# A change to a kernel

A Trainium2 kernel in Tile. Each change is traced through the code before it is run; then its result is given, and at the end why.

## The inputs

From the reference program:

~~~python
D_MODEL = 1024
BATCH = 1
SEQ = 2048
DEPTH = 1
N_MIXERS = 2
NORM_EPS = 1e-6
GLA_HEADS = 4
GLA_DK = D_MODEL // 2
GLA_DV = D_MODEL
GLA_DK_HEAD = GLA_DK // GLA_HEADS
GLA_DV_HEAD = GLA_DV // GLA_HEADS
GLA_RANK = 16
GLA_TAU = 16.0
GLA_CHUNK = 64
GLA_IN = 2 * GLA_DK + GLA_DV + GLA_RANK + GLA_DV
DSW_HEADS = 16
DSW_HEAD_DIM = D_MODEL // DSW_HEADS
DSW_WIDTH = DSW_HEADS * DSW_HEAD_DIM
DSW_GROUPS = ((128, 1), (512, 4), (2048, 16))
N_GROUPS = len(DSW_GROUPS)
DSW_IN = N_GROUPS * 3 * DSW_WIDTH + DSW_WIDTH
REL_BUCKETS = 32
REL_MAX_DIST = 2048
D_MIX = D_MODEL
M_HEADS = 4
M_DH = 96
M_W = M_HEADS * M_DH
M_CHUNK = 64
M_CONV = 4
A_HEADS = 6
A_KV = 2
A_DH = 64
A_W = A_HEADS * A_DH
A_KVW = A_KV * A_DH
WINDOW = 128
S_HEADS = 4
S_DH = 64
S_W = S_HEADS * S_DH
S_BLOCK = 128
EPS = 1e-6
SPLITS = (M_W, M_W, M_HEADS, M_HEADS, M_W,
          A_W, A_KVW, A_KVW, A_W,
          S_W, S_W, S_W, S_W)
N_IN = int(sum(SPLITS))
_drawn_inputs = setup_inputs
def setup_inputs(seed=0):
    out = dict(first_inputs(seed))
    for name, value in second_inputs(seed + 1).items():
        if name != "x":
            out[name + "_2"] = value
    return out
def setup_inputs(seed=0):
    import zlib
    import numpy as np
    out = dict(_drawn_inputs(seed))
    spreads = {}
    factors = {'g_post_2': 4.102,
     'm_conv_b_2': 6.072,
     'm_b_i_2': 64.0,
     'm_b_f_2': 24.224,
     'm_norm_g_2': 5.266,
     'm_skip_2': 8.0,
     'a_sinks_2': 25.303}
    for name, (base, spread) in spreads.items():
        noise = np.random.default_rng([zlib.crc32(name.encode()), seed]).standard_normal(out[name].shape)
        drawn = base * np.exp(spread * noise) if base else spread * noise
        out[name] = __import__('jax').numpy.asarray(drawn.astype(out[name].dtype))
    for name, factor in factors.items():
        out[name] = (out[name] * factor).astype(out[name].dtype)
    return out
~~~

## The kernel

This version passes the check below. Parts that the changes do not touch are left out, as marked.

~~~python
from contextlib import ExitStack
import numpy as np
import concourse.bass as bass
import concourse.tile as tile
from concourse import mybir
F32 = mybir.dt.float32
F32R = mybir.dt.float32r
BF16 = mybir.dt.bfloat16
U8 = mybir.dt.uint8
AF = mybir.ActivationFunctionType
OP = mybir.AluOpType
AX = mybir.AxisListType
PSUM = bass.MemoryType.PSUM
DRAM = bass.MemoryType.DRAM
S = 2048
D = 1024
T = 256
NT = S // T
NK = D // 128
EPS = 1e-6
class K:
    def __init__(self, tc, I, O, ctx):
        self.tc, self.nc, self.I, self.O, self.ctx = tc, tc.nc, I, O, ctx
        nc = self.nc
        P = self.pool
# ... lines 26 to 29 left out
        dram = lambda n, s: self.dp.tile(s, F32, name=n)
# ... lines 31 to 38 left out
        io = cp.tile([128, 128], F32, name="io")
        nc.gpsimd.iota(io, pattern=[[1, 128]], base=0, channel_multiplier=-1,
                       allow_small_or_imprecise_dtypes=True)
        self.io = io
        self.ident = cp.tile([128, 128], F32, name="ident")
        nc.vector.tensor_scalar(self.ident, io, 0.0, None, op0=OP.is_equal)
        self.ones = cp.tile([128, 128], F32, name="ones")
        nc.vector.memset(self.ones, 1.0)
        self.epsc = cp.tile([128, 1], F32, name="epsc")
# ... lines 48 to 51 left out
    def pool(self, name, bufs, space=None):
        kw = {} if space is None else dict(space=space)
        if space is not DRAM:
            kw["reuse_waits"] = "tile"
        return self.ctx.enter_context(self.tc.tile_pool(name=name, bufs=bufs, **kw))
    def phase(self, ctx, name, halves=4, hf=1, **banks):
        tp = lambda n, **kw: ctx.enter_context(self.tc.tile_pool(name=n, reuse_waits="tile", **kw))
        self.banks = banks
        self.pp = tp("ps_" + name, bufs=1, space=PSUM)
        self.wp = tp("w_" + name, bufs=1)
        self.hp = tp("h_" + name, bufs=halves)
        self.hf = hf
        return tp("sb_" + name, bufs=2)
    def behind(self, ins, before):
        self.tc.add_manual_dep(ins, before.name, mybir.DependencyInfo(mybir.DependencyClass.NoSync,
                                                                      mybir.DependencyReason.DATA), reason="table")
    def table(self, name):
        self.tab = self.nc.scalar.preload_act_table_set(name).ins
        for i in self.acts:
            self.behind(self.tab, i)
        self.acts = []
    def act(self, out, src, func, **kw):
        i = self.nc.scalar.activation(out, src, func, **kw).ins
        self.behind(i, self.tab)
        self.acts.append(i)
    def ps(self, tag, shape):
        return self.pp.tile(shape, F32, name=tag, tag=tag, bufs=self.banks[tag])
    def split(self, hi, lo, src):
        nc = self.nc
        nc.gpsimd.tensor_scalar(hi, src, 1.0, 0.0, op0=OP.mult, op1=OP.add)
        nc.vector.tensor_tensor(lo, src, hi.bitcast(F32), op=OP.subtract)
    def weights(self, src, name, n=256):
        nc = self.nc
        hi = self.wp.tile([128, NK, n], F32R, name=name + "h")
        lo = self.wp.tile([128, NK, n], F32R, name=name + "l")
        for j in range(0, NK, 2):
            st = self.sp.tile([128, 2, n], F32, name="stage", tag="stage")
            nc.sync.dma_start(st, src[:, j:j + 2, :])
            self.split(hi[:, j:j + 2, :], lo[:, j:j + 2, :], st)
        return [hi[:, k, :] for k in range(NK)], [lo[:, k, :] for k in range(NK)]
    def load_h(self, src):
        h = self.hp.tile([128, NK, T], F32, name="hf", tag="hf", bufs=self.hf)
        self.nc.sync.dma_start(h, src)
        return self.split_h(h)
    def split_h(self, h):
        his, los = [], []
        for j in range(0, NK, 4):
            hi = self.hp.tile([128, 4, T], F32R, name="hh", tag="hh")
            lo = self.hp.tile([128, 4, T], F32R, name="hl", tag="hl")
            self.split(hi, lo, h[:, j:j + 4, :])
            his += [hi[:, i, :] for i in range(4)]
            los += [lo[:, i, :] for i in range(4)]
        return his, los
    def dense3(self, out, a, ca, b, cb):
        mm = self.nc.tensor.matmul
        (ah, al), (bh, bl) = a, b
        for k in range(NK):
            mm(out, ah[k][:, ca], bh[k][:, cb], start=(k == 0), stop=False)
            mm(out, ah[k][:, ca], bl[k][:, cb], start=False, stop=False)
            mm(out, al[k][:, ca], bh[k][:, cb], start=False, stop=(k == NK - 1))
    def rstd(self, out, ss, n):
        nc = self.nc
        self.act(out, ss, AF.Ln, bias=self.epsc, scale=1.0 / n)
        self.act(out, out, AF.Exp, scale=-0.5)
    def silu_col(self, src, n, name):
        nc = self.nc
        e = self.cp.tile([128, n], F32, name=name)
        self.act(e, src, AF.Exp, scale=-1.0)
        self.act(e, e, AF.Ln, bias=self.onec)
        self.act(e, e, AF.Exp, scale=-1.0)
        nc.vector.tensor_tensor(e, src, e, op=OP.mult)
        return e
    def matvec(self, pool, w, c, col0, n):
        nc = self.nc
        acc = pool.tile([128, n], F32, name="mvacc", tag="mvacc", bufs=1)
        for k in range(NK):
            wt = pool.tile([128, n], F32, name="mvw", tag="mvw", bufs=2)
            nc.sync.dma_start(wt, w[k * 128:(k + 1) * 128, col0:col0 + n])
            for j in range(0, n, 512):
                if k == 0:
                    nc.vector.tensor_scalar(acc[:, j:j + 512], wt[:, j:j + 512], c[:, 0:1], None, op0=OP.mult)
                else:
                    nc.vector.scalar_tensor_tensor(acc[:, j:j + 512], wt[:, j:j + 512], c[:, k:k + 1],
                                                   acc[:, j:j + 512], op0=OP.mult, op1=OP.add)
        return acc
    def mod_cols(self, pool, w, c, bias, g, name):
        nc, cp = self.nc, self.cp
        G = cp.tile([128, NK], F32, name=name + "G")
        B = cp.tile([128, NK], F32, name=name + "B")
        pt = self.ps("tr", [128, 2 * NK])
        for half in range(2):
            acc = self.matvec(pool, w, c, half * D, D)
            for j in range(NK):
                nc.tensor.matmul(pt[:, half * NK + j:half * NK + j + 1], acc[:, j * 128:(j + 1) * 128], self.onec,
                                 start=True, stop=True)
        nc.vector.tensor_tensor(B, pt[:, 0:NK], bias[:, 0:NK], op=OP.add)
        nc.vector.scalar_tensor_tensor(G, pt[:, NK:2 * NK], 1.0, bias[:, NK:2 * NK], op0=OP.add, op1=OP.add)
        nc.vector.tensor_tensor(G, G, g, op=OP.mult)
        return G, B
    def column_consts(self):
        nc, cp, I = self.nc, self.cp, self.I
        def load(key, n):
            t = cp.tile([128, n], F32, name="c_" + key)
            nc.sync.dma_start(t, I[key])
            return t
        self.load_const = load
    def make_h(self, h, xs, G, B):
        nc = self.nc
        for k in range(0, NK, 2):
            pt = self.ps("mm", [128, 2, T])
# ... lines 162 to 173 left out
    def x_tile(self, wk, i):
        nc = self.nc
        x = wk.tile([128, D], F32, name="xt", tag="xt", bufs=2)
        nc.sync.dma_start(x, self.I["x"][i * 128:(i + 1) * 128, :])
        sq = wk.tile([128, D], BF16, name="xsq", tag="xsq", bufs=1)
        ss = wk.tile([128, 1], F32, name="xss", tag="xss", bufs=2)
        nc.scalar.activation(sq, x, AF.Square, accum_out=ss)
        rs = wk.tile([128, 1], F32, name="xrs", tag="xrs", bufs=2)
        self.rstd(rs, ss, D)
        nc.vector.tensor_scalar(x, x, rs, None, op0=OP.mult)
        return x
    def gla_consts(self):
        nc, cp = self.nc, self.cp
        self.smask = cp.tile([128, 8, 64], F32, name="smask")
        nc.vector.memset(self.smask, 1.0)
        nc.vector.memset(self.smask[:, :, 0:1], 0.0)
        self.cmask = cp.tile([128, 128], U8, name="cmask")
        nc.vector.tensor_scalar(self.cmask, self.io, 0.0, None, op0=OP.is_ge)
        self.at = []
        for i in range(2):
            a = cp.tile([128, 4, 128], F32, name=f"at{i}")
            nc.gpsimd.memset(a, 0.0)
            self.at.append(a)
        self.gg = cp.tile([128, 2], F32, name="gg")
        nc.sync.dma_start(self.gg, self.I["gla_g"])
        self.wal = cp.tile([17, 512], F32, name="wal")
        nc.sync.dma_start(self.wal, self.I["w_alpha"])
    def gla_pass(self, p, first):
        nc, tc, I = self.nc, self.tc, self.I
        with ExitStack() as ctx:
# ... lines 204 to 211 left out
            ST = [None, None]
            for t in range(NT):
                if first:
                    h = self.hp.tile([128, NK, T], F32, name="hf", tag="hf", bufs=self.hf)
# ... lines 216 to 223 left out
    def late_mod(self, wk, j):
        nc, I = self.nc, self.I
        w, c, col = (I["ada_w"], self.ca, 2 * D + j * 512) if j < 2 else (I["mod2_w"], self.ca2, (j - 2) * 512)
        acc = self.matvec(wk, w, c, col, 512)
        if 2 <= j < 6:
            pt = self.ps("tr", [128, 4])
# ... lines 230 to 234 left out
            else:
                G = self.G2[:, i0:i0 + 4]
# ... lines 237 to 239 left out
        pt = self.ps("tr", [1, 512])
        nc.tensor.matmul(pt, self.onec, acc, start=True, stop=True)
        row = wk.tile([1, 512], F32, name="row", tag="row", bufs=1)
        src, dst = (I["gate_b1"], self.gate1) if j < 2 else (I["gate_b2"], self.gate2)
        cs = slice((j % 2) * 512, (j % 2) * 512 + 512)
        nc.sync.dma_start(row, src[0:1, cs])
        nc.vector.tensor_tensor(row, pt, row, op=OP.add)
        if j >= 2:
            gp = wk.tile([1, 512], F32, name="gp", tag="gp", bufs=1)
# ... lines 249 to 251 left out
    def gla_tile(self, wk, p, t, hs, wq, wk_, wv0, wv1, wr0, wr1, ST):
        nc = self.nc
        mm = nc.tensor.matmul
        all_t = slice(0, T)
        v = [wk.tile([128, 2, 256], F32, name="v", tag="v", bufs=3) for _ in range(2)]
        sil = [wk.tile([128, 2, 256], F32, name="sil", tag="sil", bufs=3) for _ in range(2)]
        glr = wk.tile([17, T], F32, name="glr", tag="glr")
        nc.gpsimd.memset(glr, 1.0)
        gs = wk.tile([128, 2, 16], F32, name="gs", tag="gs")
        for i in range(2):
            tok = slice(i * 128, (i + 1) * 128)
            pv = self.ps("mm", [128, 272])
# ... lines 264 to 266 left out
        pg = self.ps("tr", [16, T])
# ... lines 268 to 270 left out
        pa = self.ps("mm", [128, 2, T])
        for hh in range(2):
            mm(pa[:, hh, :], self.wal[:, (2 * p + hh) * 128:(2 * p + hh + 1) * 128], glr, start=True, stop=True)
        la = wk.tile([128, 8, 64], F32, name="la", tag="la", bufs=1)
# ... lines 275 to 280 left out
        b = wk.tile([128, 8, 64], F32, name="b", tag="b", bufs=1)
        nc.vector.tensor_tensor_scan(b.rearrange("p a c -> p (a c)"), self.smask.rearrange("p a c -> p (a c)"), laf,
                                     0.0, op0=OP.mult, op1=OP.add)
        bm = wk.tile([128, 8, 64], F32, name="bm", tag="bm")
        nc.gpsimd.tensor_tensor(bm, b, b[:, :, 32:33].to_broadcast([128, 8, 64]), op=OP.subtract)
        E1 = wk.tile([128, 8, 64], F32, name="E1", tag="E1")
        self.act(E1, bm, AF.Exp, scale=1.0 / 16)
        self.act(bm, bm, AF.Exp, scale=-1.0 / 16)
        eb = wk.tile([128, 4, 2, 64], F32, name="eb", tag="eb", bufs=1)
        self.act(eb.rearrange("p a s c -> p (a s) c"), b, AF.Exp, scale=1.0 / 16)
        dl = wk.tile([128, 4, 2, 64], F32, name="dl", tag="dl", bufs=1)
# ... lines 292 to 294 left out
        sc = 128.0 ** -0.5
        pq = self.ps("mm", [128, 2, T])
# ... lines 297 to 301 left out
        qS = wk.tile([128, 4, 2, 64], F32, name="qS", tag="qS")
        qB = wk.tile([128, 4, 64], F32, name="qB", tag="qB", bufs=1)
# ... lines 304 to 306 left out
        pk = self.ps("mm", [128, 2, T])
# ... lines 308 to 312 left out
        kS = wk.tile([128, 4, 2, 64], F32, name="kS", tag="kS")
        kA = wk.tile([128, 4, 64], F32, name="kA", tag="kA", bufs=1)
# ... lines 315 to 317 left out
        dec = wk.tile([128, 4], F32, name="dec", tag="dec")
# ... lines 319 to 321 left out
            pv = self.ps("mm", [128, 256])
# ... lines 323 to 326 left out
            pr = self.ps("mm", [128, 2, 256])
# ... lines 328 to 334 left out
        at = self.at[t % 2]
# ... lines 336 to 339 left out
        pT = self.ps("tr", [128, 4, 128])
        for a in range(4):
            nc.tensor.transpose(pT[:, a, :], kS[:, a, :, :], self.ident)
        kT = wk.tile([128, 4, 128], F32, name="kT", tag="kT", bufs=1)
        nc.scalar.activation(kT, pT, AF.Copy)
        oT = wk.tile([128, 4, T], F32, name="oT", tag="oT", bufs=1)
        for i in range(2):
            po = self.ps("po", [128, 2, 256])
            kv = self.ps("kv", [128, 2, 256])
            last = t == NT - 1 and i == 1
            for hh in range(2):
# ... lines 351 to 354 left out
                if not last:
                    mm(kv[:, hh, :], kT[:, a, :], v[i][:, hh, :], start=True, stop=True)
                    Sn = wk.tile([128, 256], F32, name=f"S{hh}", tag=f"S{hh}")
# ... lines 358 to 363 left out
            ss = wk.tile([128, 2], F32, name="ss", tag="ss")
            og = wk.tile([128, 2, 256], F32, name="og", tag="og", bufs=1)
            for hh in range(2):
                nc.scalar.activation(og[:, hh, :], po[:, hh, :], AF.Square, accum_out=ss[:, hh:hh + 1])
            rs = wk.tile([128, 2], F32, name="rs", tag="rs")
            self.rstd(rs, ss, 256)
            for hh in range(2):
                nc.vector.scalar_tensor_tensor(og[:, hh, :], po[:, hh, :], rs[:, hh:hh + 1], sil[i][:, hh, :],
                                               op0=OP.mult, op1=OP.mult)
            pO = self.ps("tr", [128, 2, 2, 128])
            for hh in range(2):
                for e in range(2):
                    nc.tensor.transpose(pO[:, hh, e, :], og[:, hh, e * 128:(e + 1) * 128], self.ident)
            oT4 = oT.rearrange("p (h e) t -> p h e t", h=2)
            nc.scalar.activation(oT4[:, :, 0, i * 128:(i + 1) * 128], pO[:, :, 0, :], AF.Copy, scale=self.gg[:, 0:1])
            nc.vector.tensor_scalar(oT4[:, :, 1, i * 128:(i + 1) * 128], pO[:, :, 1, :], self.gg[:, 1:2], None,
                                    op0=OP.mult)
        nc.sync.dma_start(self.oT[t][:, 4 * p:4 * p + 4, :], oT)
    def block1(self):
        nc, tc, I = self.nc, self.tc, self.I
# ... lines 384 to 386 left out
        g1 = self.load_const("norm_g", NK)
        self.ca = self.silu_col(c1, NK, "ca1")
        with ExitStack() as ctx:
            mv = self.phase(ctx, "mv1", tr=1)
            self.G1, self.B1 = self.mod_cols(mv, I["ada_w"], self.ca, b1, g1, "m1")
        self.gla_consts()
        self.ca2 = self.silu_col(self.load_const("c2", NK), NK, "ca2")
        self.b2 = self.load_const("mod2_b", 24)
        self.g2 = self.load_const("g_pre", NK)
        self.G2 = self.cp.tile([128, NK], F32, name="G2")
        self.B2 = self.cp.tile([128, NK], F32, name="B2")
        self.gla_pass(0, True)
        self.gla_pass(1, False)
        self.out1_pass()
    def bcast(self, tile_, src):
        self.nc.sync.dma_start(tile_, src.to_broadcast(tile_.shape))
    def out1_pass(self):
        nc, I = self.nc, self.I
        with ExitStack() as ctx:
            wk = self.phase(ctx, "out1", mm=4, tr=2)
            W = [self.weights(I["w_out1"][j], f"wo{j}") for j in range(4)]
            gate = wk.tile([128, D], F32, name="gate", tag="gate", bufs=1)
            self.bcast(gate, self.gate1[0:1, :])
            fg = wk.tile([128, D], F32, name="fg", tag="fg", bufs=1)
            self.bcast(fg, I["final_g"][0:1, :])
            prev = None
            for t in range(NT):
                hs = self.load_h(self.oT[t])
                xs = []
                for i in range(2):
                    r0 = t * T + i * 128
                    x = wk.tile([128, D], F32, name="x", tag="x", bufs=2)
                    nc.sync.dma_start(x, I["x"][r0:r0 + 128, :])
                    xr = wk.tile([128, D], F32, name="xr", tag="xr", bufs=2)
                    for half in range(2):
                        py = self.ps("mm", [128, 512])
# ... lines 423 to 428 left out
                    st = wk.tile([128, 4], F32, name="st", tag="st")
                    sq = wk.tile([128, D], BF16, name="sq", tag="sq", bufs=1)
# ... lines 431 to 436 left out
                    xn = wk.tile([128, D], F32, name="xn", tag="xn", bufs=4)
# ... lines 438 to 443 left out
    def put_h2(self, wk, t, xs):
        h = wk.tile([128, NK, T], F32, name="h2", tag="h2", bufs=1)
        self.make_h(h, xs, self.G2, self.B2)
        self.nc.sync.dma_start(self.h2T[t], h)
    def fm(self, out, W, c0, hs):
        self.dense3(out, W, slice(c0, c0 + 128), hs, slice(0, T))
    def stack_k(self, ka, kb, pk, cols):
        nc = self.nc
        nc.scalar.activation(ka[0:64, cols], pk[0:64, :], AF.Copy)
        nc.scalar.activation(kb[64:128, cols], pk[64:128, :], AF.Copy)
        nc.vector.tensor_tensor(ka[64:128, cols], pk[0:64, :], ka[0:64, cols].bitcast(F32), op=OP.subtract)
        nc.vector.tensor_tensor(kb[0:64, cols], pk[64:128, :], kb[64:128, cols].bitcast(F32), op=OP.subtract)
    def stack_q(self, qs, pq):
        nc = self.nc
        for h in range(2):
            src = pq[h * 64:h * 64 + 64, :]
            own = qs[h * 64:h * 64 + 64, h, 0, :]
            for half in range(2):
                nc.scalar.activation(qs[half * 64:half * 64 + 64, h, 0, :], src, AF.Copy)
            for half in range(2):
                nc.vector.tensor_tensor(qs[half * 64:half * 64 + 64, h, 1, :], src, own.bitcast(F32), op=OP.subtract)
    def stick_pass(self):
        nc, I = self.nc, self.I
        mm = nc.tensor.matmul
        with ExitStack() as ctx:
            wk = self.phase(ctx, "stick", halves=3, mm=2, z=2, aT=2, po0=1, po1=1)
            self.table("sigmoid_and_others")
            wk_ = self.weights(I["c_w"][1], "sk")
            wq = self.weights(I["c_w"][0], "sq")
            wv = self.weights(I["c_wx"], "sv", 264)
            wz = self.weights(I["c_w"][2], "sz")
            kst = [wk.tile([128, S], F32R, name=f"kst{h}", tag=f"kst{h}", bufs=1) for h in range(4)]
            v = wk.tile([128, S // 128, 256], F32, name="sv", tag="sv", bufs=1)
            zero = self.cp.tile([128, 1], F32, name="zero")
            nc.vector.memset(zero, 0.0)
            for t in range(NT):
                hs = self.load_h(self.h2T[t])
                qs, sz = [], wk.tile([128, 2, T], F32, name="sz", tag="sz")
                for b in range(2):
                    p = self.ps("mm", [128, T])
                    self.fm(p, wk_, b * 128, hs)
                    self.stack_k(kst[2 * b], kst[2 * b + 1], p, slice(t * T, t * T + T))
                for b in range(2):
                    p = self.ps("mm", [128, T])
                    self.fm(p, wq, b * 128, hs)
                    q = wk.tile([128, 2, 2, T], F32R, name=f"q{b}", tag=f"q{b}")
                    self.stack_q(q, p)
                    qs.append(q)
                for i in range(2):
                    p = self.ps("mm", [128, 264])
                    self.dense3(p, hs, slice(i * 128, i * 128 + 128), wv, slice(0, 264))
                    nc.scalar.activation(v[:, 2 * t + i, :], p[:, 0:256], AF.Copy)
                    nc.vector.tensor_copy(self.gsm[:, 2 * t + i, :], p[:, 256:264])
                pz = self.ps("mm", [128, 2, T])
                for b in range(2):
                    self.fm(pz[:, b, :], wz, b * 128, hs)
                self.act(sz, pz, AF.Sigmoid)
                nc.vector.tensor_tensor(sz, pz, sz, op=OP.mult)
                y = wk.tile([128, 2, T], F32, name="ys", tag="ys", bufs=1)
                for i in range(2):
                    for b in range(2):
                        self.stick_rows(wk, 2 * t + i, b, qs[b], i, kst, v, zero, y, sz)
                nc.sync.dma_start(self.yT[t][:, 6:8, :], y)
    def stick_rows(self, wk, n, b, q, i, kst, v, zero, y, sz):
        nc = self.nc
        mm = nc.tensor.matmul
        po = self.ps(f"po{b}", [128, 128])
        carry = [None, None]
        end = (n + 1) * 128
        first = True
        while end > 0:
            w = min(512, end)
# ... lines 516 to 518 left out
            for h in range(2):
                pz = self.ps("z", [128, w])
                ks = kst[2 * b + h][:, s0:end]
                mm(pz, q[:, h, 0, i * 128:i * 128 + 128], ks, start=True, stop=False)
                mm(pz, q[:, h, 1, i * 128:i * 128 + 128], ks, start=False, stop=True)
                be = wk.tile([128, 512], F32, name="be", tag="be", bufs=4)
                ke = wk.tile([128, 516], F32, name="ke", tag="ke", bufs=4)
                self.act(ke[:, 0:w], pz, AF.Sigmoid, scale=-0.125)
                self.act(be[:, 0:w], pz, AF.Sigmoid, scale=0.125)
                if first:
                    for tl, fill in ((ke, 1.0), (be, 0.0)):
                        d = tl[:, w - 128:w]
                        nc.gpsimd.affine_select(d, d, pattern=[[-1, 128]], compare_op=OP.is_gt, fill=fill, base=0,
                                                channel_multiplier=1)
                    nc.gpsimd.memset(ke[:, w:w + 1], 1.0)
                else:
                    nc.gpsimd.tensor_scalar(ke[:, w:w + 1], carry[h], 1.0, 0.0, op0=OP.mult, op1=OP.add)
                nc.vector.tensor_tensor_scan(ke[:, 0:w][:, ::-1], ke[:, 0:w][:, ::-1], zero.to_broadcast([128, w]),
                                             ke[:, w:w + 1], op0=OP.mult, op1=OP.add)
                nc.vector.tensor_tensor(be[:, 0:w], be[:, 0:w], ke[:, 1:w + 1], op=OP.mult)
                carry[h] = ke[:, 0:1]
                pa = self.ps("aT", [128, 4, 128])
                for j in range(nb):
                    nc.tensor.transpose(pa[:, j, :], be[:, j * 128:(j + 1) * 128], self.ident)
                aT = wk.tile([128, 4, 128], F32, name="aT", tag="aT", bufs=3)
                if h == 0:
                    nc.scalar.activation(aT[:, 0:nb, :], pa[:, 0:nb, :], AF.Copy)
                else:
                    nc.vector.tensor_copy(aT[:, 0:nb, :], pa[:, 0:nb, :])
                aTs.append(aT)
            for j in range(nb):
                for h in range(2):
                    c = (2 * b + h) * 64
                    mm(po[h * 64:h * 64 + 64, :], v[:, s0 // 128 + j, c:c + 64], aTs[h][:, j, :],
                       start=first and j == 0, stop=s0 == 0 and j == nb - 1)
            first = False
            end = s0
        nc.vector.tensor_tensor(y[:, b, i * 128:i * 128 + 128], po, sz[:, b, i * 128:i * 128 + 128], op=OP.mult)
    def silu_exp(self, out, src, tmp):
        nc = self.nc
        self.act(tmp, src, AF.Exp, scale=-1.0)
        self.act(tmp, tmp, AF.Ln, bias=self.onec)
        self.act(tmp, tmp, AF.Exp, scale=-1.0)
        nc.vector.tensor_tensor(out, src, tmp, op=OP.mult)
    def swa_pass(self):
        nc, I = self.nc, self.I
        with ExitStack() as ctx:
            wk = self.phase(ctx, "swa", mm=2, sc=2, pT=2, po=1, tr=1)
            self.table("natural_log_exp_and_others")
            W = [self.weights(I["d_w"][j], f"aw{j}") for j in range(4)]
            sink = wk.tile([128, 6], F32, name="sink", tag="sink", bufs=1)
            self.bcast(sink, I["sinks"][0:1, :])
            rel = wk.tile([128, 256], F32, name="rel", tag="rel", bufs=1)
            nc.gpsimd.iota(rel, pattern=[[-1, 256]], base=128, channel_multiplier=1,
                           allow_small_or_imprecise_dtypes=True)
            bias = wk.tile([128, 3, 2, 256], F32, name="bias", tag="bias", bufs=1)
            for g in range(3):
                for kv in range(2):
                    bt = bias[:, g, kv, :]
                    nc.vector.tensor_scalar(bt, rel, -float(np.float32(2.0 ** (-8.0 * (kv * 3 + g + 1) / 6))), None,
                                            op0=OP.mult)
                    nc.gpsimd.affine_select(bt, bt, pattern=[[-1, 256]], compare_op=OP.is_ge, fill=-1e30, base=128,
                                            channel_multiplier=1)
                    nc.gpsimd.affine_select(bt, bt, pattern=[[1, 256]], compare_op=OP.is_gt, fill=-1e30, base=0,
                                            channel_multiplier=-1)
            kold, v = None, {}
            for t in range(NT):
                hs = self.load_h(self.h2T[t])
                p = self.ps("mm", [128, T])
                self.fm(p, W[1], 128, hs)
                kst = [wk.tile([128, T + 128], F32R, name=f"akst{h}", tag=f"akst{h}") for h in range(2)]
                self.stack_k(kst[0], kst[1], p, slice(128, T + 128))
                if t:
                    for h in range(2):
                        nc.gpsimd.tensor_scalar(kst[h][:, 0:128], kold[h][:, T:T + 128].bitcast(F32), 1.0, 0.0,
                                                op0=OP.mult, op1=OP.add)
                kold = kst
                p = self.ps("mm", [128, T])
                self.fm(p, W[2], 0, hs)
                vf = wk.tile([128, T], F32, name="vf", tag="vf", bufs=1)
                nc.scalar.activation(vf, p, AF.Copy)
                pt = self.ps("tr", [128, 2, 128])
                for i in range(2):
                    nc.tensor.transpose(pt[:, i, :], vf[:, i * 128:(i + 1) * 128], self.ident)
                for i in range(2):
                    v[2 * t + i] = wk.tile([128, 128], F32, name="av", tag="av", bufs=5)
                    nc.vector.tensor_copy(v[2 * t + i], pt[:, i, :])
                qs = []
                for g in range(3):
                    p = self.ps("mm", [128, T])
                    self.fm(p, W[g // 2], (g % 2) * 128, hs)
                    q = wk.tile([128, 2, 2, T], F32R, name=f"q{g}", tag=f"q{g}")
                    self.stack_q(q, p)
                    qs.append(q)
                sz = wk.tile([128, 3, T], F32, name="az", tag="az")
                for g in range(3):
                    p = self.ps("mm", [128, T])
                    self.fm(p, W[2 + (g + 1) // 2], ((g + 1) % 2) * 128, hs)
                    self.silu_exp(sz[:, g, :], p, sz[:, g, :])
                y = wk.tile([128, 3, T], F32, name="ya", tag="ya", bufs=1)
                for i in range(2):
                    self.swa_rows(wk, 2 * t + i, i, qs, kst, v, bias, sink, y, sz)
                nc.sync.dma_start(self.yT[t][:, 3:6, :], y)
                if t == 3:
                    self.mlstm_stats(wk)
    def swa_rows(self, wk, n, i, qs, kst, v, bias, sink, y, sz):
        nc = self.nc
        mm = nc.tensor.matmul
        lo = 128 if n == 0 else 0
        nb = 1 if n == 0 else 2
        mx = wk.tile([128, 6], F32, name="mx", tag="mx")
        den = wk.tile([128, 6], F32, name="den", tag="den")
        es = wk.tile([128, 6], F32, name="es", tag="es")
        ss = []
        for g in range(3):
            p = self.ps("sc", [128, 2, 256])
            for kv in range(2):
                ks = kst[kv][:, i * 128 + lo:i * 128 + 256]
                for part in range(2):
                    mm(p[:, kv, lo:], qs[g][:, kv, part, i * 128:i * 128 + 128], ks, start=part == 0, stop=part == 1)
            s = wk.tile([128, 2, 256], F32, name="s", tag="s", bufs=6)
            nc.vector.scalar_tensor_tensor(s[:, :, lo:], p[:, :, lo:], 0.125, bias[:, g, :, lo:],
                                           op0=OP.mult, op1=OP.add)
            nc.vector.tensor_reduce(mx[:, 2 * g:2 * g + 2], s[:, :, lo:], axis=AX.X, op=OP.max)
            ss.append(s)
        nc.vector.tensor_tensor(mx, mx, sink, op=OP.max)
        nc.vector.tensor_scalar(mx, mx, -1.0, None, op0=OP.mult)
        nc.vector.tensor_tensor(es, sink, mx, op=OP.add)
        for g in range(3):
            for kv in range(2):
                j = 2 * g + kv
                self.act(ss[g][:, kv, lo:], ss[g][:, kv, lo:], AF.Exp, bias=mx[:, j:j + 1],
                                     accum_out=den[:, j:j + 1])
        self.act(es, es, AF.Exp)
        nc.vector.tensor_tensor(den, den, es, op=OP.add)
        nc.vector.reciprocal(den, den)
        for g in range(3):
            for kv in range(2):
                j = 2 * g + kv
                nc.vector.tensor_scalar(ss[g][:, kv, lo:], ss[g][:, kv, lo:], den[:, j:j + 1], None, op0=OP.mult)
        po = self.ps("po", [128, 3, 128])
        pTs = {}
        for sb in range(2 - nb, 2):
            for kv in range(2):
                pt = self.ps("pT", [128, 3, 128])
                for g in range(3):
                    nc.tensor.transpose(pt[:, g, :], ss[g][:, kv, sb * 128:(sb + 1) * 128], self.ident)
                pT = wk.tile([128, 3, 128], F32, name="pT", tag="pT", bufs=4)
                if kv == 0:
                    nc.scalar.activation(pT, pt, AF.Copy)
                else:
                    nc.vector.tensor_copy(pT, pt)
                pTs[sb, kv] = pT
        for sb in range(2 - nb, 2):
            for kv in range(2):
                mm(po[kv * 64:kv * 64 + 64, :, :], v[n - 1 + sb][:, kv * 64:kv * 64 + 64], pTs[sb, kv],
                   start=sb == 2 - nb, stop=sb == 1)
        nc.vector.tensor_tensor(y[:, :, i * 128:i * 128 + 128], po, sz[:, :, i * 128:i * 128 + 128], op=OP.mult)
    def mlstm_stats(self, wk):
        nc, I = self.nc, self.I
        NC = S // 128
        one = lambda n, s: wk.tile(s, F32, name=n, tag=n, bufs=1)
        bif = one("bif", [128, 8])
        self.bcast(bif, I["m_bif"][0:1, :])
        g = one("gate8", [128, NC, 8])
        nc.vector.tensor_tensor(g, self.gsm, bif[:, None, :].to_broadcast([128, NC, 8]), op=OP.add)
        x, e = g[:, :, 4:8], one("ge", [128, NC, 4])
        nc.scalar.activation(e, x, AF.Abs)
        self.act(e, e, AF.Exp, scale=-1.0)
        self.act(e, e, AF.Ln, bias=self.onec)
        nc.vector.scalar_tensor_tensor(x, x, 0.0, e, op0=OP.min, op1=OP.subtract)
        rm = one("rmask", [4, 4, 128])
        nc.gpsimd.memset(rm, 1.0)
        nc.gpsimd.memset(rm[:, :, 0:1], 0.0)
        mp = one("mprev", [4, NC + 1])
        nc.vector.memset(mp[:, 0:1], 0.0)
        self.mst = self.cp.tile([128, NC, 3, 4], F32, name="mst")
        flat = lambda a: a.rearrange("p c t -> p (c t)")
        for c0 in range(0, NC, 4):
            li, b, m = one("liR", [4, 4, 128]), one("lfR", [4, 4, 128]), one("mR", [4, 4, 128])
            for half, dst in ((0, li), (4, b)):
                pt = self.ps("tr", [4, 4, 128])
                for j in range(4):
                    nc.tensor.transpose(pt[:, j, :], g[:, c0 + j, half:half + 4], self.ident)
                nc.vector.tensor_copy(dst, pt)
            nc.vector.tensor_tensor_scan(flat(m), flat(b), flat(li), mp[:, c0:c0 + 1], op0=OP.add, op1=OP.max)
            nc.vector.tensor_copy(mp[:, c0 + 1:c0 + 5], m[:, :, 127])
            nc.vector.tensor_tensor_scan(flat(b), flat(rm), flat(b), 0.0, op0=OP.mult, op1=OP.add)
            pt = self.ps("tr", [128, 4, 3, 4])
            def columns(j, src):
                for c in range(4):
                    nc.tensor.transpose(pt[:, c, j, :], src[:, c, :], self.ident[0:4, 0:4])
            nc.vector.tensor_tensor(li, li, b, op=OP.subtract)
            columns(0, li)
            nc.vector.tensor_tensor(b, b, m, op=OP.subtract)
            ts = slice(c0 * 128, c0 * 128 + 512)
            nc.sync.dma_start(self.rows[0][:, ts], flat(b))
            ws = one("wsR", [4, 4, 128])
            nc.vector.tensor_tensor(ws, li, b[:, :, 127:128].to_broadcast([4, 4, 128]), op=OP.add)
            self.act(ws, ws, AF.Exp)
            columns(1, ws)
            win = one("winR", [4, 4, 128])
            nc.vector.tensor_tensor(win, b, mp[:, c0:c0 + 4, None].to_broadcast([4, 4, 128]), op=OP.add)
            self.act(win, win, AF.Exp)
            nc.sync.dma_start(self.rows[1][:, ts], flat(win))
            self.act(m, m, AF.Exp, scale=-1.0)
            columns(2, m)
            nc.vector.tensor_copy(self.mst[:, c0:c0 + 4], pt)
    def mlstm_pass(self):
        nc, I = self.nc, self.I
        mm = nc.tensor.matmul
        with ExitStack() as ctx:
            wk = self.phase(ctx, "mlstm", mm=2, qk=1, st=1, nu=1, tr=2, kv=1)
            W = [self.weights(I["e_w"][j], f"mw{j}") for j in range(4)]
            W.append(self.weights(I["e_wh"], "mw4", 128))
            one = lambda n, s: wk.tile(s, F32, name=n, tag=n, bufs=1)
            def const(key, shape):
                t = one("c_" + key, shape)
                nc.sync.dma_start(t, I[key])
                return t
# ... lines 739 to 743 left out
            for t in range(NT):
                hs = self.load_h(self.h2T[t])
                bc = []
                for j in range(2):
                    bc.append(wk.tile([128, 4, T], F32, name=f"bc{j}", tag=f"bc{j}", bufs=2 - j))
                    nc.sync.dma_start(bc[j], self.rows[j:j + 1, :, t * T:t * T + T].to_broadcast([128, 4, T]))
                ub = wk.tile([128, 3, T + 3], F32, name="ub", tag="ub")
# ... lines 751 to 755 left out
                cu = wk.tile([128, 3, T], F32, name="cu", tag="cu")
                ca = wk.tile([128, 3, T], F32, name="ca", tag="ca", bufs=1)
                for j in range(3):
                    p = self.ps("mm", [128, T])
# ... lines 760 to 767 left out
                vf = wk.tile([128, 3, T], F32, name="vf", tag="vf", bufs=1)
                for j in range(3):
                    p = self.ps("mm", [128, T])
# ... lines 771 to 773 left out
                for i in range(2):
                    pt = self.ps("tr", [128, 3, 128])
                    for j in range(3):
                        nc.tensor.transpose(pt[:, j, :], vf[:, j, i * 128:(i + 1) * 128], self.ident)
                    v = wk.tile([128, 4, 98], F32, name="v", tag="v", bufs=3)
# ... lines 779 to 782 left out
                qT = wk.tile([96, 4, T], F32, name="qT", tag="qT")
                kT = wk.tile([96, 4, T], F32, name="kT", tag="kT")
                for w, dst, scale in ((wk_, kT, 1.0), (wq, qT, 96.0 ** -0.5)):
                    for hp in range(2):
                        p = self.ps("qk", [96, 2, T])
# ... lines 788 to 795 left out
                sz = wk.tile([128, 3, T], F32, name="mz", tag="mz")
                for j in range(3):
                    p = self.ps("mm", [128, T])
                    self.fm(p, W[(6 + j) // 2], ((6 + j) % 2) * 128, hs)
                    self.silu_exp(sz[:, j, :], p, sz[:, j, :])
                y = wk.tile([128, 3, T], F32, name="ym", tag="ym", bufs=1)
# ... lines 802 to 804 left out
    def mlstm_chunk(self, wk, c, i, qT, kT, v, bc, Cs, cu, y, sz, hg, sk):
        nc = self.nc
        mm = nc.tensor.matmul
# ... lines 808 to 810 left out
        w = wk.tile([128, 4, 128], F32, name="w", tag="w")
# ... lines 812 to 820 left out
        if Cs is not None:
            qw = wk.tile([96, 4, 128], F32, name="qw", tag="qw", bufs=1)
# ... lines 823 to 827 left out
        if not last:
            pt = self.ps("tr", [128, 4, 96])
            for h in range(4):
                nc.tensor.transpose(pt[:, h, :], kT[:, h, tok], self.ident[0:96, 0:96])
            kw = wk.tile([128, 4, 96], F32, name="kw", tag="kw", bufs=1)
            nc.vector.tensor_tensor(kw, pt, mst[:, c, 1, :, None].to_broadcast([128, 4, 96]), op=OP.mult)
            pk = self.ps("kv", [96, 4, 97])
            for h in range(4):
                mm(pk[:, h, :], kw[:, h, :], v[:, h, 0:97], start=True, stop=True)
            Cn = wk.tile([96, 4, 97], F32, name="Cn", tag="Cn")
# ... lines 838 to 845 left out
        sm = wk.tile([128, 4, 4], F32, name="sm", tag="sm")
        r, ss, d, hn = sm[:, 0, :], sm[:, 1, :], sm[:, 2, :], wk.tile([128, 4, 96], F32, name="hn", tag="hn")
# ... lines 848 to 853 left out
        nc.vector.tensor_tensor(ss, ss, d, op=OP.mult)
        self.rstd(ss, ss, 96)
        nc.vector.tensor_tensor(r, r, ss, op=OP.mult)
        nc.vector.tensor_tensor(hn, pn[:, :, 0:96], r[:, :, None].to_broadcast([128, 4, 96]), op=OP.mult)
        pt = self.ps("tr", [128, 3, 128])
        hf = hn.rearrange("p h e -> p (h e)")
# ... lines 860 to 867 left out
    def out2_pass(self):
        nc, I = self.nc, self.I
        with ExitStack() as ctx:
            wk = self.phase(ctx, "out2", mm=6)
            W = [self.weights(I["w_out2"][j], f"wp{j}") for j in range(4)]
            gg = wk.tile([128, D], F32, name="gg2", tag="gg2", bufs=1)
            self.bcast(gg, self.gate2[0:1, :])
            for t in range(NT):
                hs = self.load_h(self.yT[t])
                for i in range(2):
                    r0 = t * T + i * 128
                    x = wk.tile([128, D], F32, name="x", tag="x", bufs=3)
                    nc.sync.dma_start(x, self.x1[r0:r0 + 128, :])
                    st = wk.tile([128, 4], F32, name="st", tag="st")
                    sq = wk.tile([128, D], BF16, name="sq", tag="sq", bufs=1)
                    pys = []
                    for half in range(2):
                        py = self.ps("mm", [128, 512])
# ... lines 886 to 893 left out
                    y = wk.tile([128, D], F32, name="y", tag="y", bufs=3)
# ... lines 895 to 900 left out
    def block2(self):
        self.gsm = self.cp.tile([128, S // 128, 8], F32, name="gsm")
        self.stick_pass()
        self.swa_pass()
        self.mlstm_pass()
        self.out2_pass()
MBLK = (((0, 0),), ((1, 0), (2, 1)), ((3, 1), (4, 2)), ((5, 2),))
def prep(inp):
    f = lambda a: np.ascontiguousarray(np.asarray(a))
    col = lambda a: f(np.asarray(a).reshape(-1, 128).T)
    W = {}
# ... lines 912 to 929 left out
    row = lambda a: f(np.asarray(a).reshape(1, -1))
# ... lines 931 to 941 left out
    MU, MV, MI, MZ, AQ, AK, AV, AZ, SQ, SK, SV, SZ = 0, 384, 768, 776, 1160, 1544, 1672, 1800, 2184, 2440, 2696, 2952
# ... lines 943 to 966 left out
def build(tc, I, O):
    with ExitStack() as ctx:
        k = K(tc, I, O, ctx)
        k.block1()
        k.block2()
def kernel(**inputs):
# ... lines 973 to 975 left out
    W = prep(inputs)
    I, arrays = {}, {}
    for key, a in W.items():
        arrays[f"in_{key}"] = a
        I[key] = nc.dram_tensor(f"in_{key}", a.shape, mybir.dt.from_np(a.dtype), kind="ExternalInput").ap()
    out = nc.dram_tensor("out", (S, D), F32, kind="ExternalOutput").ap()
# ... lines 982 to 986 left out
~~~

## The check

Each version is built for the chip and then run in the instruction-level simulator with its race detector on. The run must end, and the outputs must be finite and agree with the reference within bounds. A version can fail by a data race, a semaphore race, a deadlock, NaN or inf, wrong values, a read of memory that it has not written, or a refusal by the build. The simulator fills memory that was never written with NaN and refuses most reads of bytes that still belong to an earlier tile. Tile gives a tile its slot at its first write; tiles of one tag take their slots in the order in which the code first writes them, while other ready work may be reordered; a deadlock over slots is found when the kernel is built.

## Change 1, to the kernel above

~~~diff
--- before.py
+++ after.py
@@ -54,13 +54,15 @@
         if space is not DRAM:
             kw["reuse_waits"] = "tile"
         return self.ctx.enter_context(self.tc.tile_pool(name=name, bufs=bufs, **kw))
-    def phase(self, ctx, name, halves=4, hf=1, **banks):
+    def scratch(self, ctx, name, bufs):
+        return ctx.enter_context(self.tc.tile_pool(name=name, bufs=bufs, side="right", reuse_waits="tile"))
+    def phase(self, ctx, name, halves=4, hf=1, pool_lo=(), **banks):
         tp = lambda n, **kw: ctx.enter_context(self.tc.tile_pool(name=n, reuse_waits="tile", **kw))
         self.banks = banks
         self.pp = tp("ps_" + name, bufs=1, space=PSUM)
         self.wp = tp("w_" + name, bufs=1)
         self.hp = tp("h_" + name, bufs=halves)
-        self.hf = hf
+        self.hf, self.pool_lo = hf, pool_lo
         return tp("sb_" + name, bufs=2)
     def behind(self, ins, before):
         self.tc.add_manual_dep(ins, before.name, mybir.DependencyInfo(mybir.DependencyClass.NoSync,
@@ -76,10 +78,10 @@
         self.acts.append(i)
     def ps(self, tag, shape):
         return self.pp.tile(shape, F32, name=tag, tag=tag, bufs=self.banks[tag])
-    def split(self, hi, lo, src):
+    def split(self, hi, lo, src, eng=None):
         nc = self.nc
         nc.gpsimd.tensor_scalar(hi, src, 1.0, 0.0, op0=OP.mult, op1=OP.add)
-        nc.vector.tensor_tensor(lo, src, hi.bitcast(F32), op=OP.subtract)
+        (eng or nc.vector).tensor_tensor(lo, src, hi.bitcast(F32), op=OP.subtract)
     def weights(self, src, name, n=256):
         nc = self.nc
         hi = self.wp.tile([128, NK, n], F32R, name=name + "h")
@@ -94,11 +96,12 @@
         self.nc.sync.dma_start(h, src)
         return self.split_h(h)
     def split_h(self, h):
+        nc = self.nc
         his, los = [], []
         for j in range(0, NK, 4):
             hi = self.hp.tile([128, 4, T], F32R, name="hh", tag="hh")
             lo = self.hp.tile([128, 4, T], F32R, name="hl", tag="hl")
-            self.split(hi, lo, h[:, j:j + 4, :])
+            self.split(hi, lo, h[:, j:j + 4, :], nc.gpsimd if j in self.pool_lo else None)
             his += [hi[:, i, :] for i in range(4)]
             los += [lo[:, i, :] for i in range(4)]
         return his, los
@@ -121,11 +124,11 @@
         self.act(e, e, AF.Exp, scale=-1.0)
         nc.vector.tensor_tensor(e, src, e, op=OP.mult)
         return e
-    def matvec(self, pool, w, c, col0, n):
+    def matvec(self, pool, w, c, col0, n, bufs=2):
         nc = self.nc
         acc = pool.tile([128, n], F32, name="mvacc", tag="mvacc", bufs=1)
         for k in range(NK):
-            wt = pool.tile([128, n], F32, name="mvw", tag="mvw", bufs=2)
+            wt = pool.tile([128, n], F32, name="mvw", tag="mvw", bufs=bufs)
             nc.sync.dma_start(wt, w[k * 128:(k + 1) * 128, col0:col0 + n])
             for j in range(0, n, 512):
                 if k == 0:
@@ -140,7 +143,7 @@
         B = cp.tile([128, NK], F32, name=name + "B")
         pt = self.ps("tr", [128, 2 * NK])
         for half in range(2):
-            acc = self.matvec(pool, w, c, half * D, D)
+            acc = self.matvec(pool, w, c, half * D, D, 6)
             for j in range(NK):
                 nc.tensor.matmul(pt[:, half * NK + j:half * NK + j + 1], acc[:, j * 128:(j + 1) * 128], self.onec,
                                  start=True, stop=True)
@@ -387,7 +390,9 @@
         g1 = self.load_const("norm_g", NK)
         self.ca = self.silu_col(c1, NK, "ca1")
         with ExitStack() as ctx:
-            mv = self.phase(ctx, "mv1", tr=1)
+            self.banks = dict(tr=1)
+            self.pp = ctx.enter_context(self.tc.tile_pool(name="ps_mv", bufs=1, space=PSUM, reuse_waits="tile"))
+            mv = self.scratch(ctx, "mv1", 1)
             self.G1, self.B1 = self.mod_cols(mv, I["ada_w"], self.ca, b1, g1, "m1")
         self.gla_consts()
         self.ca2 = self.silu_col(self.load_const("c2", NK), NK, "ca2")
@@ -456,12 +461,15 @@
     def stack_q(self, qs, pq):
         nc = self.nc
         for h in range(2):
-            src = pq[h * 64:h * 64 + 64, :]
-            own = qs[h * 64:h * 64 + 64, h, 0, :]
-            for half in range(2):
-                nc.scalar.activation(qs[half * 64:half * 64 + 64, h, 0, :], src, AF.Copy)
-            for half in range(2):
-                nc.vector.tensor_tensor(qs[half * 64:half * 64 + 64, h, 1, :], src, own.bitcast(F32), op=OP.subtract)
+            own, other = slice(h * 64, h * 64 + 64), slice(64 - h * 64, 128 - h * 64)
+            nc.scalar.activation(qs[own, h, :], pq[own, :], AF.Copy)
+            nc.scalar.activation(qs[other, h, :], pq[own, :], AF.Copy)
+            nc.vector.tensor_tensor(qs[own, 2 + h, :], pq[own, :], qs[own, h, :].bitcast(F32), op=OP.subtract)
+            nc.gpsimd.memset(qs[other, 2 + h, :].bitcast(F32), 0.0)
+    def qk(self, out, qs, h, qt, ks):
+        mm = self.nc.tensor.matmul
+        mm(out, qs[:, h, qt], ks, start=True, stop=False)
+        mm(out, qs[:, 2 + h, qt], ks, start=False, stop=True)
     def stick_pass(self):
         nc, I = self.nc, self.I
         mm = nc.tensor.matmul
@@ -474,6 +482,7 @@
             wz = self.weights(I["c_w"][2], "sz")
             kst = [wk.tile([128, S], F32R, name=f"kst{h}", tag=f"kst{h}", bufs=1) for h in range(4)]
             v = wk.tile([128, S // 128, 256], F32, name="sv", tag="sv", bufs=1)
+            self.nmul = 0
             zero = self.cp.tile([128, 1], F32, name="zero")
             nc.vector.memset(zero, 0.0)
             for t in range(NT):
@@ -486,7 +495,7 @@
                 for b in range(2):
                     p = self.ps("mm", [128, T])
                     self.fm(p, wq, b * 128, hs)
-                    q = wk.tile([128, 2, 2, T], F32R, name=f"q{b}", tag=f"q{b}")
+                    q = wk.tile([128, 4, T], F32R, name=f"q{b}", tag=f"q{b}")
                     self.stack_q(q, p)
                     qs.append(q)
                 for i in range(2):
@@ -519,8 +528,7 @@
             for h in range(2):
                 pz = self.ps("z", [128, w])
                 ks = kst[2 * b + h][:, s0:end]
-                mm(pz, q[:, h, 0, i * 128:i * 128 + 128], ks, start=True, stop=False)
-                mm(pz, q[:, h, 1, i * 128:i * 128 + 128], ks, start=False, stop=True)
+                self.qk(pz, q, h, slice(i * 128, i * 128 + 128), ks)
                 be = wk.tile([128, 512], F32, name="be", tag="be", bufs=4)
                 ke = wk.tile([128, 516], F32, name="ke", tag="ke", bufs=4)
                 self.act(ke[:, 0:w], pz, AF.Sigmoid, scale=-0.125)
@@ -535,7 +543,9 @@
                     nc.gpsimd.tensor_scalar(ke[:, w:w + 1], carry[h], 1.0, 0.0, op0=OP.mult, op1=OP.add)
                 nc.vector.tensor_tensor_scan(ke[:, 0:w][:, ::-1], ke[:, 0:w][:, ::-1], zero.to_broadcast([128, w]),
                                              ke[:, w:w + 1], op0=OP.mult, op1=OP.add)
-                nc.vector.tensor_tensor(be[:, 0:w], be[:, 0:w], ke[:, 1:w + 1], op=OP.mult)
+                eng = nc.gpsimd if self.nmul % 4 == 3 else nc.vector
+                self.nmul += 1
+                eng.tensor_tensor(be[:, 0:w], be[:, 0:w], ke[:, 1:w + 1], op=OP.mult)
                 carry[h] = ke[:, 0:1]
                 pa = self.ps("aT", [128, 4, 128])
                 for j in range(nb):
@@ -563,7 +573,7 @@
     def swa_pass(self):
         nc, I = self.nc, self.I
         with ExitStack() as ctx:
-            wk = self.phase(ctx, "swa", mm=2, sc=2, pT=2, po=1, tr=1)
+            wk = self.phase(ctx, "swa", pool_lo=(4,), mm=2, sc=2, pT=2, po=1, tr=1)
             self.table("natural_log_exp_and_others")
             W = [self.weights(I["d_w"][j], f"aw{j}") for j in range(4)]
             sink = wk.tile([128, 6], F32, name="sink", tag="sink", bufs=1)
@@ -607,7 +617,7 @@
                 for g in range(3):
                     p = self.ps("mm", [128, T])
                     self.fm(p, W[g // 2], (g % 2) * 128, hs)
-                    q = wk.tile([128, 2, 2, T], F32R, name=f"q{g}", tag=f"q{g}")
+                    q = wk.tile([128, 4, T], F32R, name=f"q{g}", tag=f"q{g}")
                     self.stack_q(q, p)
                     qs.append(q)
                 sz = wk.tile([128, 3, T], F32, name="az", tag="az")
@@ -619,8 +629,10 @@
                 for i in range(2):
                     self.swa_rows(wk, 2 * t + i, i, qs, kst, v, bias, sink, y, sz)
                 nc.sync.dma_start(self.yT[t][:, 3:6, :], y)
-                if t == 3:
-                    self.mlstm_stats(wk)
+                if t == 0:
+                    self.mlstm_gates(wk)
+                if 2 <= t < 6:
+                    self.mlstm_stats(wk, (t - 2) * 4)
     def swa_rows(self, wk, n, i, qs, kst, v, bias, sink, y, sz):
         nc = self.nc
         mm = nc.tensor.matmul
@@ -634,8 +646,7 @@
             p = self.ps("sc", [128, 2, 256])
             for kv in range(2):
                 ks = kst[kv][:, i * 128 + lo:i * 128 + 256]
-                for part in range(2):
-                    mm(p[:, kv, lo:], qs[g][:, kv, part, i * 128:i * 128 + 128], ks, start=part == 0, stop=part == 1)
+                self.qk(p[:, kv, lo:], qs[g], kv, slice(i * 128, i * 128 + 128), ks)
             s = wk.tile([128, 2, 256], F32, name="s", tag="s", bufs=6)
             nc.vector.scalar_tensor_tensor(s[:, :, lo:], p[:, :, lo:], 0.125, bias[:, g, :, lo:],
                                            op0=OP.mult, op1=OP.add)
@@ -653,9 +664,8 @@
         nc.vector.tensor_tensor(den, den, es, op=OP.add)
         nc.vector.reciprocal(den, den)
         for g in range(3):
-            for kv in range(2):
-                j = 2 * g + kv
-                nc.vector.tensor_scalar(ss[g][:, kv, lo:], ss[g][:, kv, lo:], den[:, j:j + 1], None, op0=OP.mult)
+            nc.gpsimd.tensor_tensor(ss[g][:, :, lo:], ss[g][:, :, lo:],
+                                    den[:, 2 * g:2 * g + 2, None].to_broadcast([128, 2, 256 - lo]), op=OP.mult)
         po = self.ps("po", [128, 3, 128])
         pTs = {}
         for sb in range(2 - nb, 2):
@@ -674,7 +684,7 @@
                 mm(po[kv * 64:kv * 64 + 64, :, :], v[n - 1 + sb][:, kv * 64:kv * 64 + 64], pTs[sb, kv],
                    start=sb == 2 - nb, stop=sb == 1)
         nc.vector.tensor_tensor(y[:, :, i * 128:i * 128 + 128], po, sz[:, :, i * 128:i * 128 + 128], op=OP.mult)
-    def mlstm_stats(self, wk):
+    def mlstm_gates(self, wk):
         nc, I = self.nc, self.I
         NC = S // 128
         one = lambda n, s: wk.tile(s, F32, name=n, tag=n, bufs=1)
@@ -693,8 +703,13 @@
         mp = one("mprev", [4, NC + 1])
         nc.vector.memset(mp[:, 0:1], 0.0)
         self.mst = self.cp.tile([128, NC, 3, 4], F32, name="mst")
+        self.mtmp = g, rm, mp
+    def mlstm_stats(self, wk, c0):
+        nc = self.nc
+        one = lambda n, s: wk.tile(s, F32, name=n, tag=n, bufs=1)
+        g, rm, mp = self.mtmp
         flat = lambda a: a.rearrange("p c t -> p (c t)")
-        for c0 in range(0, NC, 4):
+        if True:
             li, b, m = one("liR", [4, 4, 128]), one("lfR", [4, 4, 128]), one("mR", [4, 4, 128])
             for half, dst in ((0, li), (4, b)):
                 pt = self.ps("tr", [4, 4, 128])
~~~

### Trace

1. Hunks in order.
- `scratch`: new SBUF pool with `side="right"`; `phase` gains `pool_lo`.
- `split`: the `lo` subtract may run on a given engine.
- `split_h`: GpSimd makes `lo` when `j in self.pool_lo`; tags `hh`, `hl`.
- `matvec`/`mod_cols`: tag `mvw` gets 6 slots of [128,1024] fp32.
- `block1`: PSUM pool `ps_mv` (`tr=1`) and scratch `mv1` replace `phase`.
- `stack_q`, `qk`: q becomes [128,4,T]; the `other` half of `lo` is a GpSimd memset to 0.
- `stick_pass`/`stick_rows`: `nmul`; every fourth `be` multiply on GpSimd.
- `swa_pass`: `pool_lo=(4,)`; `mlstm_gates` at t=0, `mlstm_stats` at t=2..5.
- `swa_rows`: `qk`; normalisation by `den` on GpSimd with a broadcast.
- `mlstm_stats` split in two, sharing `self.mtmp = g, rm, mp`.

2. `block1` without `phase`. Does `mod_cols` need `wp`, `hp`, `hf` or `pool_lo`? It uses `self.ps("tr", ...)`, `pool` and `cp` only; `banks` and `pp` are set on the two new lines. `pt` is [128,16] fp32, 64 bytes, one bank. `mvw` takes 6 × 4 KiB and `mvacc` 4 KiB: 28 KiB per partition in a phase that holds little else. The `mvacc` tile of half 1 has one slot and needs the eight matmuls of half 0 to finish; those depend only on half 0's `acc` and on `pt`, so there is no cycle. `pool_lo` is first read in `split_h`, and every printed pass calls `phase` first. The head of `gla_pass` is left out. The Trainium skill does not say what `side="right"` does.

3. `split` on GpSimd, swa only, j=4. `hi` is written by `nc.gpsimd.tensor_scalar`, then `nc.gpsimd.tensor_tensor(lo, src, hi.bitcast(F32))` reads it. All three operands are SBUF tiles, so the ban on PSUM is kept. Is the read of `hi` ordered? The Trainium skill, page "GPSIMD Engine Reference", warns that consecutive Pool instructions are no barrier between cores. Here both instructions cover partitions 0..127 with the same partition mapping, so each core reads what it wrote, and Tile also records the read-after-write on tile `hi`. The output is an F32R tile written directly, the form of the GpSimd line just above it.

4. `stack_q` values. For `ka` (h=0): partitions 0:64 hold k_hi and 64:128 hold k_lo. For `kb` (h=1): 64:128 hold k_hi and 0:64 hold k_lo. So `own` is the k_hi half in both cases: h=0 gives `own`=0:64, `other`=64:128; h=1 gives `own`=64:128, `other`=`slice(0,64)`.
- First matmul, `qs[:, h, qt]`: q_hi on both halves gives q_hi·k_hi + q_hi·k_lo.
- Second, `qs[:, 2 + h, qt]`: q_lo on `own`, 0 on `other`, gives q_lo·k_hi.
The term that goes is q_lo·k_lo, the product of two rounding residues; `dense3` leaves out the same term, and it is second order against the score. All four planes are written on all 128 partitions: 0 and 1 by two copies each, 2 and 3 by subtract plus memset. The tile keeps 4 × 256 × 4 = 4 KiB. The subtract has one PSUM input and one SBUF input, both starting at `own`.

5. Producer of the zero half. The line is `nc.gpsimd.memset(qs[other, 2 + h, :].bitcast(F32), 0.0)`, and the second matmul in `qk` reads these bytes as F32R. Is an F32-typed write a legal producer for an F32R matmul operand? Every other writer of an F32R tile here (`hi`, `lo`, `ka`, `kb`, the `kst` carry, the other three writes of `qs`) writes through the F32R view, and `bitcast(F32)` appears only on reads. This memset is the one write through an F32 view. The Trainium skill, page "DMA: Bandwidth & Descriptors", says a float32r destination always counts as a cast, so the two types are told apart; on engine producers for matmul operands the Trainium skill does not say. In value 0.0 is all-zero bits and needs no rounding. The memory is SBUF and the start partition is 0 or 64. The point stays open as a possible refusal.

6. PSUM flags in `qk`. In `stick_rows` the pair is unchanged. In `swa_rows`, `p` is [128,2,256] fp32, 2 KiB, one bank. Order: kv=0 start, kv=0 stop, kv=1 start, kv=1 stop. The Trainium skill, page "PSUM — Partial Sum Buffer", says a start clears the bank's bits but not its data and that matmuls complete in program order. The kv=0 group has ended when kv=1 starts, so its sums stand.

7. `be` multiply. n=0, b=0: `nmul` 0,1 on VectorE; b=1: 2 on VectorE, 3 on GpSimd. `be` and `ke` are SBUF. The GpSimd multiply reads `ke[:, 1:w + 1]` after the VectorE scan and the transposes read `be` after it, both tracked through the tiles. Slots: `ke` has 4; chunk c holds two, and chunk c+1 reads `carry[h]` while holding two more, 4 in all. Chunk c+2, h=0 needs chunk c's first `ke` released, whose last readers are this multiply and the carry copy of chunk c+1, both earlier in code. No cycle arises.

8. `den` normalisation. Column j = 2g+kv, and `den[:, 2g:2g+2, None]` broadcasts to [128,2,256-lo] against `ss[g][:, :, lo:]`: n=0 gives width 128, later n give 256. Columns 0:128 at n=0 stay untouched, and the transposes there use sb=1 only. All six `den` columns are written by `accum_out` before the reciprocal. Operands are SBUF; a broadcast input on GpSimd has the form of the `bm` line in `gla_tile`, with step 0 in the last dim only.

9. Gates at t=0. `self.gsm` is read whole; `stick_pass` wrote all 16 blocks before `swa_pass`. The table set loaded at the top of `swa_pass` covers Exp and Ln. `g`, `rm`, `mp` have their own one-slot tags and are allocated once, so they live until t=5.

10. Stats by trip. t=2: c0=0 reads `mp[:, 0:1]` (memset), writes 1..4. t=3: c0=4 reads column 4, writes 5..8. t=5: c0=12 writes 13..16 of 17 columns and `mst[:, 12:16]`; `ts` ends at 2048. All 16 chunks are covered before `mlstm_pass`.

11. The single `tr` bank in swa. Code order: swa `pt` of t=2, stats `pt` ×3, swa `pt` of t=3. The third stats `pt` is held until the copy to `mst`; its inputs `li`, `m`, `ws` come from earlier `tr` tiles already released. The swa `pt` releases after two copies into `av` (5 slots): at t=3, v6 takes v1's slot and v7 takes v2's, both last read by rows n≤3 of t=1. Nothing in stats depends on t+1, so the chain moves forward. The tags are those of the old function, so the pool's total is the same.

12. Weighing. Values, coverage, slot chains and engine rules close in steps 2–4 and 6–11. Open are the F32-typed memset into an F32R matmul operand (step 5) and `side="right"` (step 2); either would show as a build refusal, but no printed line shows one. The riskiest new access is that memset; on data it is closed by `qs[other, 2 + h, :]` meeting only k_lo with exact zeros. The forecast is a narrow pass, with refusal the first alternative.

Verdict before the run: it passes the check (chance of passing: 57 in 100).

### Result

The version passed the check.

## Why change 1 passed

A near version failed with a data race:

~~~text
PsumBankConflict: PSUM bank conflict (core 0): PE WRITE(sc_16321) and the earlier PE WRITE(sc_16321) both use PSUM bank 3, partitions 0-31, and nothing orders them: the earlier instruction is PE instruction #10144 and engine PE is only synchronized with PE instructions through #10094. PSUM collision: two Tensor Engine matmuls from different row tiles (stationary operands at SBUF partitions 0 and 64, tiling mode 64x128) write the same PSUM bank quadrant (partitions 0-127 and 0-127) without ordering. The PE array runs different row tiles of one tiling mode concurrently; on trn2 this is NRT error 1004 (PSUM_COLLISION) at 4 or more fp32 columns per matmul and silently wrong sums at 1-2 columns.
[cut]
~~~

From that version to this one:

~~~diff
--- before.py
+++ after.py
@@ -465,10 +465,10 @@
             nc.scalar.activation(qs[own, h, :], pq[own, :], AF.Copy)
             nc.scalar.activation(qs[other, h, :], pq[own, :], AF.Copy)
-            nc.vector.tensor_tensor(qs[own, 2, :], pq[own, :], qs[own, h, :].bitcast(F32), op=OP.subtract)
+            nc.vector.tensor_tensor(qs[own, 2 + h, :], pq[own, :], qs[own, h, :].bitcast(F32), op=OP.subtract)
+            nc.gpsimd.memset(qs[other, 2 + h, :].bitcast(F32), 0.0)
     def qk(self, out, qs, h, qt, ks):
         mm = self.nc.tensor.matmul
-        own = slice(h * 64, h * 64 + 64)
         mm(out, qs[:, h, qt], ks, start=True, stop=False)
-        mm(out, qs[own, 2, qt], ks[own], start=False, stop=True)
+        mm(out, qs[:, 2 + h, qt], ks, start=False, stop=True)
     def stick_pass(self):
         nc, I = self.nc, self.I
@@ -496,5 +496,5 @@
                     p = self.ps("mm", [128, T])
                     self.fm(p, wq, b * 128, hs)
-                    q = wk.tile([128, 3, T], F32R, name=f"q{b}", tag=f"q{b}")
+                    q = wk.tile([128, 4, T], F32R, name=f"q{b}", tag=f"q{b}")
                     self.stack_q(q, p)
                     qs.append(q)
@@ -618,5 +618,5 @@
                     p = self.ps("mm", [128, T])
                     self.fm(p, W[g // 2], (g % 2) * 128, hs)
-                    q = wk.tile([128, 3, T], F32R, name=f"q{g}", tag=f"q{g}")
+                    q = wk.tile([128, 4, T], F32R, name=f"q{g}", tag=f"q{g}")
                     self.stack_q(q, p)
                     qs.append(q)
~~~

The exposed place is `qk` in `swa_rows`. Tile `p = self.ps("sc", [128, 2, 256])` is 2 × 256 × 4 = 2048 bytes, one bank, and both `kv` values write it on partitions 0-127.

The near version's second matmul was `mm(out, qs[own, 2, qt], ks[own], ...)`, with 64 rows. For kv=0 its stationary operand starts at partition 0, for kv=1 at 64: the two row tiles that the message names, both writing `sc_16321`.

The rule stands in the message and in the Trainium skill, page "PSUM — Partial Sum Buffer", and they agree: different row tiles of one tiling mode may not write one bank and quadrant at once, and software must order them. Outputs here are 128 or 256 columns wide, above the 4 at which error 1004 is raised.

The passing version uses `qs[:, 2 + h, qt]` against the whole `ks`. All four matmuls into `p` span 128 rows, so no two come from different row tiles. `nc.gpsimd.memset(qs[other, 2 + h, :].bitcast(F32), 0.0)` makes that possible: the extra 64 rows are written, and they multiply k_lo by zero. The `[128, 4, T]` tile gives each head its own `lo` plane.

The F32-view memset into an F32R operand built and simulated; on a chip it is not run.

The trace in hindsight. Step 4 decided the values and the coverage of all four planes. Step 6 found the shared `sc` bank but tested only the accumulation bits. Its "matmuls complete in program order" does not exclude overlap between row tiles, and it never noted that the 128-row operands close that hazard. Step 12 ranked the memset as the main risk, though it is the line that permits those operands.

The result settles both open doubts for the build: the memset of step 5 and `side="right"` of step 2 were accepted. Step 2 rested on the left-out head of `gla_pass`; step 8 leaned on the form of the `bm` line.

To carry over. When a change alters which partitions a matmul's operands cover, list every matmul that writes the same PSUM bank with its start partition and row count. Unordered writes from different row tiles of one tiling mode into one bank and quadrant collide, and zero-padding the operand to 128 rows avoided that here.
